# A change to a kernel

A Trainium2 kernel in raw Bass. Each change is traced through the code before it is run; then its result is given, and at the end why.

## The inputs

From the reference program:

~~~python
D_MODEL = 1024
BATCH = 1
SEQ = 1024
DEPTH = 1
D_MIX = D_MODEL
D_LRU = D_MIX // 2
D_SGU = D_MIX - D_LRU
LRU_HEADS = 8
LRU_HEAD_DIM = D_LRU // LRU_HEADS
CONV_WIDTH = 4
LRU_C = 8.0
SGU_HEADS = 8
SGU_HEAD_DIM = D_SGU // SGU_HEADS
CHUNK = 128
N_EXPERTS = 32
TOP_K = 4
D_EXPERT = D_MODEL
SWIGLU_ALPHA = 1.702
SWIGLU_LIMIT = 7.0
EXPERT_BLOCK = 128
EPS = 1e-6
kernel_name = 'hymba_style_rglru_sgu_moe_adaln_layer'
_drawn_inputs = setup_inputs
def setup_inputs(seed: int = 0) -> dict:
    key = jax.random.key(seed)
    ks = jax.random.split(key, 32)
    f32 = jnp.float32
    L = DEPTH
    def nrm(k, shape, scale):
        return jax.random.normal(k, shape, f32) * scale
    def gain(k, shape):
        return 1.0 + 0.1 * jax.random.normal(k, shape, f32)
    a0 = jax.random.uniform(ks[12], (L, D_LRU), f32, 0.9, 0.999)
    a_base = a0 ** (1.0 / LRU_C)
    lru_lambda = jnp.log(a_base) - jnp.log1p(-a_base)
    return {
        'x': nrm(ks[0], (BATCH, SEQ, D_MODEL), 1.0),
        'c': nrm(ks[1], (BATCH, D_MODEL), 1.0),
        'ada_w': nrm(ks[2], (L, D_MODEL, 6 * D_MODEL), 0.5 * D_MODEL ** -0.5),
        'ada_b': nrm(ks[3], (L, 6 * D_MODEL), 0.02),
        'norm1_g': gain(ks[4], (L, D_MODEL)),
        'w_in': nrm(ks[5], (L, D_MODEL, 2 * D_MIX), D_MODEL ** -0.5),
        'conv_w': nrm(ks[6], (L, CONV_WIDTH, D_LRU), CONV_WIDTH ** -0.5),
        'conv_b': nrm(ks[7], (L, D_LRU), 0.02),
        'lru_wr': nrm(ks[8], (L, LRU_HEADS, LRU_HEAD_DIM, LRU_HEAD_DIM), LRU_HEAD_DIM ** -0.5),
        'lru_br': nrm(ks[9], (L, D_LRU), 0.1),
        'lru_wi': nrm(ks[10], (L, LRU_HEADS, LRU_HEAD_DIM, LRU_HEAD_DIM), LRU_HEAD_DIM ** -0.5),
        'lru_bi': nrm(ks[11], (L, D_LRU), 0.1),
        'lru_lambda': lru_lambda,
        'sgu_ln_g': gain(ks[13], (L, D_SGU)),
        'sgu_ln_b': nrm(ks[14], (L, D_SGU), 0.02),
        'sgu_w': nrm(ks[15], (L, SGU_HEADS, CHUNK, CHUNK), 0.5 * CHUNK ** -0.5),
        'sgu_b': 1.0 + nrm(ks[16], (L, SGU_HEADS, CHUNK), 0.1),
        'gnorm_lru_g': gain(ks[17], (L, D_LRU)),
        'gnorm_sgu_g': gain(ks[18], (L, D_SGU)),
        'w_out': nrm(ks[19], (L, D_MIX, D_MODEL), D_MIX ** -0.5),
        'norm2_g': gain(ks[20], (L, D_MODEL)),
        'router_w': nrm(ks[21], (L, D_MODEL, N_EXPERTS), D_MODEL ** -0.5),
        'router_b': nrm(ks[22], (L, N_EXPERTS), 0.01),
        'exp_w_gu': nrm(ks[23], (L, N_EXPERTS, D_MODEL, 2 * D_EXPERT), D_MODEL ** -0.5),
        'exp_b_gu': nrm(ks[24], (L, N_EXPERTS, 2 * D_EXPERT), 0.02),
        'exp_w_down': nrm(ks[25], (L, N_EXPERTS, D_EXPERT, D_MODEL), D_EXPERT ** -0.5),
        'exp_b_down': nrm(ks[26], (L, N_EXPERTS, D_MODEL), 0.02),
        'final_g': gain(ks[27], (D_MODEL,)),
    }
def setup_inputs(seed=0):
    import zlib
    import numpy as np
    out = dict(_drawn_inputs(seed))
    spreads = {}
    factors = {'conv_b': 2.976,
     'lru_br': 7.272,
     'lru_bi': 4.824,
     'sgu_ln_g': 5.187,
     'sgu_ln_b': 50.203,
     'router_b': 4.954,
     'exp_b_gu': 8.0,
     'exp_b_down': 8.0,
     'sgu_b': 3.448}
    for name, (base, spread) in spreads.items():
        noise = np.random.default_rng([zlib.crc32(name.encode()), seed]).standard_normal(out[name].shape)
        drawn = base * np.exp(spread * noise) if base else spread * noise
        out[name] = __import__('jax').numpy.asarray(drawn.astype(out[name].dtype))
    for name, factor in factors.items():
        out[name] = (out[name] * factor).astype(out[name].dtype)
    return out
~~~

## The kernel

This version passes the check below. Parts that the changes do not touch are left out, as marked.

~~~python
from contextlib import ExitStack
import concourse.bass as bass
from concourse import mybir
F32 = mybir.dt.float32
BF16 = mybir.dt.bfloat16
I32 = mybir.dt.int32
ACT = mybir.ActivationFunctionType
ALU = mybir.AluOpType
AX = mybir.AxisListType
P = 128
D = 1024
S = 1024
KT = D // P
TT = S // P
BANK = 512
DL = 512
CT = DL // P
NE = 32
TOPK = 4
SLOTS = 128
NB = S // SLOTS
UNIT = 32
UMAX = SLOTS // UNIT
MAX_ITEMS = NE + S * TOPK // SLOTS
MAX_UNITS = NE + S * TOPK // UNIT
ROUND = float(2 ** 23)
# ... lines 27 to 30 left out
TRASH = SLOTS
SEMW = 16
# ... lines 33 to 40 left out
SH1, SC1, G1, SH2, SC2, G2 = (8 * i for i in range(6))
DENSE = [("ada", 0), ("ada", 1), ("ada", 2), ("ada", 3), ("win", 0), ("ada", 4), ("ada", 5), ("win", 1),
         ("ada", 6), ("ada", 7), ("win", 2), ("ada", 8), ("ada", 9), ("win", 3), ("ada", 10), ("ada", 11),
         ("wout", 0), ("wout", 1)]
DENSE_AT = {key: n for n, key in enumerate(DENSE)}
# ... lines 46 to 53 stand in the diff
TURNED_AFTER = {3: (0, 1, 2), 4: (3,), 5: (4,), 6: (5,), 7: (7,)}
def bank_jobs():
    jobs = [("cols", 0, "dve")]
    jobs += [("mod", j, "dve") for j in range(4)]
    jobs += [("zT", (k, th), "dve" if k % 2 else "act") for th in range(2) for k in range(KT)]
    jobs += [("xa", (m, th), "dve") for m in range(CT) for th in range(2)]
    jobs += [("g1row", q, "dve") for q in range(2)]
# ... lines 61 to 106 left out
BANKS = 8
# ... lines 108 to 115 left out
def build(nc, ins, out):
    x, c, ada_w, ada_b = ins["x"][0], ins["c"], ins["ada_w"][0], ins["ada_b"]
    w_in, w_out = ins["w_in"][0], ins["w_out"][0]
    w_gu, w_down = ins["exp_w_gu"][0], ins["exp_w_down"][0]
# ... lines 120 to 123 left out
    with ExitStack() as ctx:
        def sb(name, shape, dt=F32):
            return ctx.enter_context(nc.sbuf_tensor(name, shape, dt))
        def sem(name):
            return ctx.enter_context(nc.semaphore(name))
        big = sb("big", [P, 6, 4096])
        r1 = sb("r1", [P, 8192])
        r2 = sb("r2", [P, 16384])
        psum = ctx.enter_context(nc.psum_tensor("psum", [P, BANKS, BANK], F32))
# ... lines 133 to 150 left out
        router_s = s5[:, 2560:2816].rearrange("p (k e) -> p k e", k=KT)
        shift_w = s5[:, 2816:3072].rearrange("p (k e) -> p k e", k=KT)
        shift_sum = s5[:, 3072:3104]
        lgT_sb = s5[:, 3104:3360].rearrange("p (h n) -> p h n", h=2)
        zT = r1[:, :].rearrange("p (k n) -> p k n", k=KT)
# ... lines 156 to 163 left out
        z2T = r2[:, 4096:8192].rearrange("p (k n) -> p k n", k=KT)
        z_quarters = r2[:, 0:1024].rearrange("p (u n) -> p u n", u=UMAX)
        z_blocks = r2[:, 1024:2048].rearrange("p (u k n) -> p u k n", u=UMAX, k=KT)
        izT = r2[:, 2048:3072].rearrange("p (k n) -> p k n", k=KT)
        actT = r2[:, 3072:4096].rearrange("p (u k n) -> p u k n", u=UMAX, k=KT)
# ... lines 169 to 173 left out
        y_sb = r2[:, 6656:7680].rearrange("p (u n) -> p u n", u=UMAX)
        bias_rows = r2[:, 8192:8192 + 2 * BIAS]
        onehot = r2[:, 9728:10240].bitcast(BF16).rearrange("p (t n) -> p t n", t=TT)
        repeat = r2[:, 10240:10496].bitcast(BF16).rearrange("p (u i n) -> p u i n", u=UMAX, i=4)
        quarter_of = r2[:, 11008:11008 + LISTS * UMAX].bitcast(I32)
        gate_of = r2[:, 11392:11392 + LISTS * UMAX]
        iota_s = r2[:, 12288:13312]
        gate_tab = r2[:, 13312:14080].bitcast(BF16).rearrange("p (e t i) -> p e t i", e=NE, t=TT)
        consts_b = s5[:, 3840:4096].bitcast(BF16)
        rt = r2[:, 14592:16384]
        rank = rt[:, 1088:1344].rearrange("p (t e) -> p t e", t=TT)
# ... lines 185 to 191 stand in the diff
        prow = r2[:, 0:P]
        cols = sb("cols", [P, NROWS])
        cact = sb("cact", [P, KT])
        mod = sb("mod", [P, 48])
        scale1 = sb("scale1", [P, KT])
        affine2 = sb("affine2", [P, 2, KT])
        scale2 = affine2[:, 0, :]
        gacc = sb("gacc", [P, 2, 512])
        g1row = sb("g1row", [P, D])
# ... lines 201 to 208 left out
        bn2 = sb("bn2", [P, TT, 2])
        rb_rows = sb("rb_rows", [P, NE])
        g2_rows = sb("g2_rows", [P, 256])
        first6 = sb("first6", [P, TT, 6], BF16)
        ident_b = sb("ident_b", [P, TABLE], BF16)
# ... lines 214 to 220 stand in the diff
        slot_quarter = sb("slot_quarter", [P, 2, UMAX])
        quarter = sb("quarter", [P, 1])
        shift2 = sb("shift2", [P, 2, KT])
        cur6 = g1row[:, 384:408].bitcast(BF16).rearrange("p (t i) -> p t i", t=TT)
        lst_b = g1row[:, 408:411].bitcast(BF16)
        rows6 = g1row[:, 416:440].rearrange("p (u i) -> p u i", i=6)
        row_t = g1row[:, 440:452].rearrange("p (a u) -> p a u", a=3)
        gate_cur = g1row[:, 452:456]
        gather_idx = sb("gather_idx", [P, UMAX], I32)
        scatter_idx = sb("scatter_idx", [P, UMAX], I32)
# ... lines 231 to 273 left out
        bias_in = sem("bias_in")
# ... lines 275 to 280 left out
        items_filled = sem("items_filled")
        first_in = [sem(f"first_in{u}") for u in range(UMAX)]
        first_blocked = sem("first_blocked")
        first_made = [sem(f"first_made{c}") for c in range(2)]
        exp_made = sem("exp_made")
        top_made = sem("top_made")
# ... lines 287 to 292 stand in the diff
        hot_made = sem("hot_made")
        list_made = sem("list_made")
        list_read = sem("list_read")
        idx_made = sem("idx_made")
        rows_in = sem("rows_in")
# ... lines 298 to 320 left out
        fing_in = sem("fing_in")
        fin_sum = sem("fin_sum")
        fin_root = sem("fin_root")
        fin_rstd = sem("fin_rstd")
        fin_scaled = sem("fin_scaled")
# ... lines 326 to 332 stand in the diff
            with eng.If_lt(units, u + 1):
                eng.nop()
            with eng.Else():
                body()
                eng.nop()
        def bank_of(n):
            return psum[:, n % BANKS, :]
        def wait_drained(eng, n):
            who, count = drained_by(n)
            eng.wait_ge(act_drained if who == "act" else dve_drained, count)
        LAST_ACT = sum(j[2] == "act" for j in JOBS)
        LAST_DVE = sum(j[2] == "dve" for j in JOBS)
        def gu_slab(k):
            at = (k % 2) * 2048
            return big[:, SLOT_OF_PAIR[k // 2], at:at + 2048]
        def down_slab(f):
            at = (f % 4) * D
            return big[:, SLOT_OF_PAIR[4 + f // 4], at:at + D]
        def chunk_tile(q):
            if q < 8:
                return gu_slab(q)
            at = (q % 2) * 2048
# ... lines 355 to 362 stand in the diff
            for name, rows in PARAM_ROWS:
                src = ins[name]
                pat = {2: "a (r p) -> (a r) p", 3: "a w (r p) -> (a w r) p"}[len(src.shape)]
                sp_.dma_start(prow[ROW[name]:ROW[name] + rows, :], src.rearrange(pat, p=P)).then_inc(param_in, SEMW)
            for n, (kind, j) in enumerate(DENSE):
                if n == DENSE_SLOTS:
                    for t in range(TT):
                        sp_.dma_start(x_rows[:, t, :], x[t * P:(t + 1) * P, :]).then_inc(x_in[t], SEMW)
                if n >= DENSE_SLOTS:
                    old, i = DENSE[n - DENSE_SLOTS]
                    if old == "ada":
                        sp_.wait_ge(gemv_made, i + 1)
                    else:
                        last = ("v", TT - 1) if i == 3 else (("xa", "ya", "u")[i], (CT - 1, 1))
                        sp_.wait_ge(filled, JOB[last] + 1)
                w = {"ada": ada_w, "win": w_in, "wout": w_out}[kind]
                sp_.dma_start(ring((kind, j)), w[:, j * 512:(j + 1) * 512].rearrange("(k p) n -> p k n", p=P)
                              ).then_inc(dense_in[n % DENSE_SLOTS], SEMW)
            sp_.wait_ge(filled, JOB[("v", TT - 1)] + 1)
            for t in range(TT):
# ... lines 383 to 397 stand in the diff
                    sp_.wait_ge(gemv_made, 12)
                if q == 4:
                    sp_.wait_ge(filled, JOB[("ssq", (1, 1))] + 1)
                if q == 6:
                    sp_.wait_ge(filled, JOB[("wo", (TT - 1, 1))] + 1)
                    sp_.wait_ge(hs_out, SEMW * (2 + TT))
# ... lines 404 to 427 stand in the diff
                          ).then_inc(fing_in, SEMW)
            units = sp_.value_load(items_i[0:1, CUM_UNITS + NE - 1:CUM_UNITS + NE], min_val=NE, max_val=MAX_UNITS)
            sp_.wait_ge(acc_out, units * SEMW + SEMW * TT)
            for t in range(TT):
                sp_.dma_start(h_rows[:, t, :], acc_rows[t * P:(t + 1) * P, :]).then_inc(fin_in[t], SEMW)
            for t in range(TT):
                sp_.wait_ge(fin_made, t + 1)
                sp_.dma_start(out_rows[t * P:(t + 1) * P, :], h_rows[:, t, :]).then_inc(stored, SEMW)
            sp_.wait_ge(stored, SEMW * TT)
        @block.gpsimd
        def _(pool):
            chain = [0]
            def link(ins_):
                chain[0] += 1
                ins_.then_inc(pool_chain, 1)
                pool.wait_ge(pool_chain, chain[0])
            link(pool.memset(ident[:, :], 0.0))
            link(pool.affine_select(out=ident[:, :], in_=ident[:, :], compare_op=ALU.not_equal, fill=1.0, base=0,
# ... lines 446 to 448 left out
            link(pool.affine_select(out=before[:, :], in_=before[:, :], compare_op=ALU.is_gt, fill=0.0, base=0,
                                    pattern=[[1, P]], channel_multiplier=-1))
            link(pool.tensor_copy(before_b, before[:, :]))
            link(pool.tensor_copy(ones_b, ones[:, :]))
            link(pool.tensor_copy(ident_b[:, :], ident[:, 0:TABLE]))
# ... lines 454 to 456 left out
            link(pool.iota(iota_e[:, :], pattern=[[1, NE]], base=0, channel_multiplier=0,
                           allow_small_or_imprecise_dtypes=True))
            link(pool.iota(pidx[:, :], pattern=[[0, 1]], base=0, channel_multiplier=1,
# ... lines 460 to 475 left out
            pool.dma_start(wm_raw, ins["sgu_w"][0].rearrange("h t s -> t h s")).then_inc(wm_in, SEMW)
            for s in range(2):
                for bd, w in ((wr_bd, "lru_wr"), (wi_bd, "lru_wi")):
                    pool.dma_start(bd[64 * s:64 * s + 64, :, 64 * s:64 * s + 64],
                                   ins[w][0].rearrange("(c s) i o -> s i c o", s=2)[s]).then_inc(mixpar_in, SEMW)
# ... lines 481 to 483 left out
            for dst, src in ((ln_g, "sgu_ln_g"), (ln_b, "sgu_ln_b")):
                pool.dma_start(dst, ins[src].broadcast_to([P, DL])).then_inc(mixpar_in, SEMW)
            pool.dma_start(router_w, ins["router_w"][0].rearrange("(k p) e -> p k e", p=P)).then_inc(mixpar_in, SEMW)
            pool.wait_ge(const_made, 1)
            for rows in (hs_rows, acc_rows):
                pool.dma_start(rows[S:S + P, :].rearrange("p (a n) -> p a n", a=4),
                               zero[:, :].unsqueeze(1).broadcast_to([P, 4, 256])).then_inc(hs_out, SEMW)
            pool.wait_ge(filled, JOB[("zT", (KT - 1, 1))] + 1)
            pool.dma_start(g1row[:, :], ins["ada_b"][0:1, 2 * D:3 * D].broadcast_to([P, D])).then_inc(rowpar_in, SEMW)
            pool.dma_start(rb_rows[:, :], ins["router_b"].broadcast_to([P, NE])).then_inc(rowpar_in, SEMW)
# ... lines 494 to 510 left out
            pool.dma_start(shift2[:, :, :], shift_rows.rearrange("a (p k) -> p a k", k=KT)).then_inc(shift2_made, SEMW)
# ... lines 512 to 536 left out
            def gather(turn, step):
                pool.wait_ge(idx_made, turn + 1)
                pool.wait_ge(z_blocked, turn)
# ... lines 540 to 561 left out
            pool.wait_ge(items_ready, 1)
# ... lines 563 to 587 left out
            pool.wait_ge(rows_in, (total + 1) * (UMAX * SEMW))
        @block.scalar
        def _(act):
            chain = [0]
            def link(ins_):
                chain[0] += 1
                ins_.then_inc(act_chain, 1)
                act.wait_ge(act_chain, chain[0])
# ... lines 596 to 685 left out
            def turned(t):
# ... lines 687 to 689 left out
                at = (t % 4) * P
# ... lines 691 to 702 left out
            def modulate(turn, half):
                act.wait_ge(z_blocked, turn + 1)
# ... lines 705 to 718 left out
            act.wait_ge(first_blocked, 1)
# ... lines 720 to 723 left out
            for half in range(2):
                modulate_first(half, 1, UMAX).then_inc(z_made[half], 1)
            act.wait_ge(items_ready, 1)
# ... lines 727 to 752 left out
        def _(pe):
# ... lines 754 to 761 left out
            def mod_cols(j):
                b = open_bank("mod", j)
                pe.wait_ge(gemv_made, j + 1)
                for i in range(4):
                    last = pe.matmul(b[:, i:i + 1], gacc[:, j % 2, i * P:(i + 1) * P], ones[:, 0:1],
                                     start=(i == 0), stop=True, skip_group_check=True)
                last.then_inc(filled, 1)
# ... lines 769 to 772 left out
            def gate_2_row(q):
                b = open_bank("g2row", q)
                pe.wait_ge(gemv_made, 10 + q + 1)
                for i in range(2):
                    at = 32 * (2 * q + i)
                    last = pe.matmul(b[at:at + 32, 0:256], ones[:, 0:UNIT], gacc[:, q, 256 * i:256 * i + 256],
                                     start=True, stop=True, skip_group_check=True)
                last.then_inc(filled, 1)
            def project(name, key, m, th):
                b = open_bank(name, (m, th))
                w = ring(key)
                for k in range(KT):
                    last = pe.matmul(b, w[:, k, m * P:(m + 1) * P], zT[:, k, th * 512:(th + 1) * 512],
                                     start=(k == 0), stop=(k == KT - 1))
                last.then_inc(filled, 1)
# ... lines 788 to 790 left out
            pe.transpose(b[:, 0:NROWS], prow[0:NROWS, :], ident[0:NROWS, 0:NROWS]).then_inc(filled, 1)
            for j in range(4):
                mod_cols(j)
            for th in range(2):
                pe.wait_ge(x_scaled, 4 * th + 4)
                for k in range(KT):
                    b = open_bank("zT", (k, th))
                    for i in range(4):
                        last = pe.transpose(b[:, i * P:(i + 1) * P], x_rows[:, 4 * th + i, k * P:(k + 1) * P], ident[:, :])
                    last.then_inc(filled, 1)
            dense_ready(("win", 0))
            for who, drained in (("act", act_drained), ("dve", dve_drained)):
                pe.wait_ge(drained, drained_before(JOB[("zT", (KT - 1, 1))], who))
# ... lines 804 to 809 left out
            for q in range(2):
                b = open_bank("wm", q)
                for i in range(4):
                    last = pe.transpose(b[:, i * P:(i + 1) * P], wm_raw[:, 4 * q + i, :], ident[:, :])
                last.then_inc(filled, 1)
# ... lines 815 to 821 left out
            def sum_squares(grp, th):
                b = open_bank("ssq", (grp, th))
                if (grp, th) == (1, 0):
                    pe.wait_ge(squares, 2 * grp + th + 1)
                    for ct in range(CT):
                        last = pe.matmul(b, ones[:, :], lru_t[:, ct, th * 512:(th + 1) * 512],
                                         start=(ct == 0), stop=(ct == CT - 1))
                    last.then_inc(filled, 1)
# ... lines 830 to 854 left out
            def mix(t):
                pe.wait_ge(v_affine, t + 1)
                b = open_bank("mix", t)
                for hp in range(4):
                    for s in range(2):
                        h = 2 * hp + s
                        last = pe.matmul(b[64 * s:64 * s + 64, hp * P:(hp + 1) * P], v_rows[:, t, h * 64:(h + 1) * 64],
                                         wmT[:, h, :], start=(hp == 0), stop=True, skip_group_check=True)
                last.then_inc(filled, 1)
            for t in range(TT):
                b = open_bank("v", t)
                for k in range(KT):
                    last = pe.matmul(b, zT[:, k, t * P:(t + 1) * P], ring(("win", 3))[:, k, :],
                                     start=(k == 0), stop=(k == KT - 1))
                last.then_inc(filled, 1)
# ... lines 870 to 878 left out
            def turn_half(t, half):
                b = open_bank("z2T", (t, half))
                for k in range(4 * half, 4 * half + 4):
                    at = (k % 4) * P
                    last = pe.transpose(b[:, at:at + P], h_rows[:, t, k * P:(k + 1) * P], ident[:, :])
                last.then_inc(filled, 1)
# ... lines 885 to 888 left out
            def logits(th):
                b = open_bank("lgT", th)
                for half in range(2):
                    wait_drained(pe, JOB[("z2T", (4 * th + 3, half))])
                    for k in range(4 * half, 4 * half + 4):
                        for j in range(4):
                            last = pe.matmul(b[32 * j:32 * j + 32, 0:P], router_s[:, k, :], z2T[:, k, j * P:(j + 1) * P],
                                             start=(k == 0), stop=(k == KT - 1), skip_group_check=True)
                last.then_inc(filled, 1)
            def logits_by_token(th):
                b = open_bank("lg", th)
                wait_drained(pe, JOB[("lgT", th)])
                pe.transpose(b[:, 0:P], lgT_sb[:, th, :], ident[:, :]).then_inc(filled, 1)
            def rank_part(th):
                b = bank_of(JOB[("rank", 0)])
                for t in range(TT + 1):
                    for u in range(4 * th, min(t, 4 * th + 3) + 1):
                        last = pe.matmul(b[:, t * NE:(t + 1) * NE], before_b if u == t else ones_b, sel_b[:, u, :],
                                         start=(t == 0 and u == 0), stop=(u == min(t, TT - 1)), skip_group_check=True)
                return last
            for t in range(TT):
                for dh in range(2):
# ... lines 911 to 915 left out
                    for ct in range(2 * CT):
                        src = yaT if ct < CT else uT
                        last = pe.matmul(b, src[:, ct % CT, t * P:(t + 1) * P], ring(("wout", dh))[:, ct, :],
                                         start=(ct == 0), stop=(ct == 2 * CT - 1))
                    last.then_inc(filled, 1)
# ... lines 921 to 931 left out
                if t == 1:
                    b = open_bank("lbias", 0)
                    pe.wait_ge(shift_summed, 1)
                    pe.matmul(b[:, 0:NE], ones[:, :], shift_sum, start=True, stop=True).then_inc(filled, 1)
# ... lines 936 to 952 left out
            def make_list(n, release=None):
# ... lines 954 to 956 left out
                for t in range(TT):
                    values = first6[:, t, :] if isinstance(n, int) and n == 1 else cur6[:, t, :]
                    last = pe.matmul(psum[:, 6, 0:6], onehot[:, t, :], values,
                                     start=(t == 0), stop=(t == TT - 1), skip_group_check=True)
                    if t == 0 and release is not None:
                        last.then_inc(release, 1)
                last.then_inc(list_made, 1)
            def repeat_rows(n, release=None):
# ... lines 965 to 967 left out
                for u in range(UMAX):
                    ins_ = pe.matmul(psum[:, 7, 6 * u:6 * u + 6], repeat[:, u, :, :].rearrange("p i n -> p (i n)"),
                                     lst_b, start=(u == 0), stop=True, skip_group_check=True)
                    if u == 0 and release is not None:
                        ins_.then_inc(release, 1)
                ins_.then_inc(rows_repeated, 1)
# ... lines 974 to 989 stand in the diff
                pe.wait_ge(sem_, level)
            def gate_and_linear(u, half, release=None, first=False, between=None):
                for k in range(4 * half, 4 * half + 4):
                    if u == 0:
                        pe.wait_ge(w_arrived[k], SEMW if first else arrived)
                    rhs = gu_slab(k).rearrange("p (a n) -> p a n", a=2)
                    for j in range(4):
                        last = pe.matmul(psum[32 * j:32 * j + 32, u, :].rearrange("p (a n) -> p a n", a=2),
                                         izT[:, k, u * UNIT:(u + 1) * UNIT], rhs[:, :, 256 * j:256 * j + 256],
                                         start=(k == 0), stop=(k == KT - 1), skip_group_check=True)
                        if release is not None and k == 4 * half and j == 0:
                            last.then_inc(release, 1)
                    if between is not None:
                        between(k % 4)
                if half == 1:
                    last.then_inc(gu_made, 1)
            def down(u):
                for f in range(KT):
# ... lines 1008 to 1011 left out
                    if u == 0 and f % 2 == 0:
                        pe.wait_ge(w_arrived[8 + f // 2], arrived)
                    for i in range(4):
                        ins_ = pe.matmul(psum[32 * i:32 * i + 32, 4 + u % 2, 0:256],
                                         actT[:, u, f, :], down_slab(f)[:, 256 * i:256 * i + 256],
                                         start=(f == 0), stop=(f == KT - 1), skip_group_check=True)
                ins_.then_inc(dn_made, 1)
# ... lines 1019 to 1048 stand in the diff
                gate_and_linear(1, 0)
            def first_1b():
                gate_and_linear(1, 1)
            def first_2a():
                gate_and_linear(2, 0)
            def first_2b():
                gate_and_linear(2, 1)
            def first_3a():
                gate_and_linear(3, 0)
            def first_3b():
                gate_and_linear(3, 1)
# ... lines 1060 to 1072 left out
            last_item = pe.snap(total - 1)
            def gate_and_linear_of(g):
                pe.wait_ge(z_made[0], g + 1)
                gate_and_linear(0, 0)
                def first_3():
                    gate_and_linear(3, 0)
                def first_2():
                    gate_and_linear(2, 0)
# ... lines 1081 to 1115 left out
        def _(dve):
            chain = [0]
            def link(ins_):
                chain[0] += 1
                ins_.then_inc(dve_chain, 1)
                dve.wait_ge(dve_chain, chain[0])
# ... lines 1122 to 1262 left out
            def normalise_v(half):
# ... lines 1264 to 1272 left out
                for t in range(4 * half, 4 * half + 4):
                    dve.tensor_scalar(v_rows[:, t, :], v_rows[:, t, :], bn2[:, t, 0:1], rstd[:, t:t + 1],
                                      ALU.subtract, ALU.mult).then_inc(v_normed, 1)
            def gate_sgu(half):
                for t in range(4 * half, 4 * half + 4):
                    b = take("mix", t)
                    tmp = gacc[:, t % 2, :].rearrange("p (h t) -> p h t", h=4)
# ... lines 1280 to 1283 left out
                    dve.tensor_tensor(u, u, tmp, ALU.mult).then_inc(sgu_made, 1)
# ... lines 1285 to 1302 left out
            dve.tensor_reduce(shift_sum, shift_w.rearrange("p k e -> p e k"), AX.X, ALU.add).then_inc(shift_summed, 1)
# ... lines 1304 to 1313 left out
            def turned(t):
                b = take("z2T", (t, 1))
                at = (t % 4) * P
                dve.tensor_copy(z2T[:, 4:8, at:at + P], b.rearrange("p (k n) -> p k n", k=4)).then_inc(dve_drained, 1)
# ... lines 1318 to 1320 left out
            def select(th):
# ... lines 1322 to 1324 left out
                dve.tensor_tensor(lg36[:, tiles, 0:NE], b[:, 0:P].rearrange("p (t e) -> p t e", t=4),
                                  rstd[:, tiles].unsqueeze(2).broadcast_to([P, 4, NE]), ALU.mult).then_inc(dve_drained, 1)
# ... lines 1327 to 1339 left out
            for t in range(TT):
# ... lines 1341 to 1351 left out
                if t == 1:
                    b = take("lbias", 0)
                    dve.tensor_tensor(rb_rows[:, :], b[:, 0:NE], rb_rows[:, :], ALU.add).then_inc(dve_drained, 1)
# ... lines 1355 to 1369 left out
            before_of = b[:, 0:TT * NE].rearrange("p (t e) -> p t e", t=TT)
# ... lines 1371 to 1375 left out
            dve.tensor_tensor(onehot, iota_s[:, 0:SLOTS].unsqueeze(1).broadcast_to([P, TT, SLOTS]),
                              rank[:, :, 0:1].broadcast_to([P, TT, SLOTS]), ALU.is_equal).then_inc(hot_made, 1)
            link(dve.tensor_copy(run_off[:, :], b[:, TT * NE:(TT + 1) * NE]))
            link(dve.scalar_tensor_tensor(out=rank[:, :, 1:NE], in0=before_of[:, :, 1:NE], scalar=1.0,
                                          in1=sel_b[:, :, 1:NE], op0=ALU.add, op1=ALU.mult))
            def read_list(n):
                dve.wait_ge(list_made, n)
                dve.tensor_copy(lst_b, psum[:, 6, 0:6]).then_inc(list_read, 1)
            def rows_here(n, step):
                dve.wait_ge(rows_repeated, n)
                step(dve.tensor_copy(rows6, psum[:, 7, 0:6 * UMAX].rearrange("p (u i) -> p u i", i=6)))
                dve.sem_inc(rows_taken, 1)
            def make_idx(turn, step):
                step(dve.scalar_tensor_tensor(out=row_t[:, 0, :], in0=rows6[:, :, 0], scalar=float(4 * P),
# ... lines 1390 to 1392 left out
                dve.scalar_tensor_tensor(out=quarter_of[:, bass.ds(turn * UMAX, UMAX)], in0=row_t[:, 0, :],
                                         scalar=quarter[:, 0:1], in1=row_t[:, 1, :], op0=ALU.add, op1=ALU.add
                                         ).then_inc(idx_made, 1)
            def make_gates(turn, step):
                step(dve.tensor_tensor(row_t[:, 2, :], rows6[:, :, 4], rows6[:, :, 5], ALU.add))
                step(dve.tensor_tensor(gate_of[:, bass.ds(turn * UMAX, UMAX)], rows6[:, :, 3], row_t[:, 2, :], ALU.add))
            read_list(1)
            rows_here(1, link)
            make_idx(0, link)
# ... lines 1402 to 1429 stand in the diff
            link(dve.tensor_reduce(items_e, tmp, AX.X, ALU.add))
            link(dve.tensor_tensor(item_b, pidx[:, 0:1], items_b, ALU.subtract))
            link(dve.tensor_scalar(item_b, item_b, float(NB - 1), 0.0, ALU.min, ALU.max))
            link(dve.scalar_tensor_tensor(out=spare, in0=items_e, scalar=float(UMAX), in1=units_e,
                                          op0=ALU.mult, op1=ALU.subtract))
            link(dve.tensor_tensor(over, spare, items_e, ALU.subtract))
            link(dve.scalar_tensor_tensor(out=over, in0=over, scalar=0.0, in1=item_b, op0=ALU.max, op1=ALU.min))
            link(dve.tensor_tensor(less, spare, item_b, ALU.min))
            link(dve.tensor_tensor(less, less, over, ALU.add))
            link(dve.scalar_tensor_tensor(out=item_s, in0=item_b, scalar=float(UMAX), in1=less,
                                          op0=ALU.mult, op1=ALU.subtract))
            link(dve.tensor_scalar(item_s, item_s, float((NB - 1) * UMAX), 0.0, ALU.min, ALU.max))
# ... lines 1442 to 1444 left out
            link(dve.tensor_tensor(less, spare, item_b, ALU.is_gt))
            link(dve.tensor_tensor(next_b, spare, next_b, ALU.is_gt))
            link(dve.tensor_tensor(last_b, spare, last_b, ALU.is_gt))
            link(dve.tensor_tensor(less, less, next_b, ALU.add))
# ... lines 1449 to 1463 stand in the diff
                                       [:, bass.ds(e * (TT * 6), TT * 6)].rearrange("p (t i) -> p t i", t=TT))
            def make_onehot(turn):
                start = item_value(dve, IT_START, turn, 0, (NB - 1) * UMAX)
                e = item_value(dve, IT_E, turn, 0, NE - 1)
                slots = iota_s[:, bass.ds(start * UNIT, SLOTS)]
                ranks = rank.rearrange("p t e -> p (t e)")[:, bass.DynSlice(e, TT, step=NE)]
                current(e)
                dve.tensor_tensor(onehot, slots.unsqueeze(1).broadcast_to([P, TT, SLOTS]),
                                  ranks.unsqueeze(2).broadcast_to([P, TT, SLOTS]), ALU.is_equal).then_inc(hot_made, 1)
            def block_rows(turn):
                dve.wait_ge(rows_in, turn * (UMAX * SEMW))
                dve.wait_ge(z_made[0], turn)
                dve.wait_ge(z_made[1], turn)
                dve.transpose(z_blocks, z_quarters.rearrange("p u (n k) -> p u k n", k=KT)
# ... lines 1478 to 1494 left out
            with dve.Fori(0, total) as g:
                count_ = [0]
                def step(ins_):
                    count_[0] += 1
                    ins_.then_inc(dve_chain, 1)
# ... lines 1500 to 1507 stand in the diff
                    gate_u, lin_u = gate_sb[:, u % 2, :], lin_sb[:, u % 2, :]
                    dve.wait_ge(gu_made, prior + (u + 1))
                    dve.tensor_tensor(gate_u, psum[:, u, 0:256], bias_rows[:, bass.ds(bias_at, 256)], ALU.add
                                      ).then_inc(gate_biased, 1)
                    dve.scalar_tensor_tensor(out=lin_u, in0=psum[:, u, 256:512], scalar=1.0,
                                             in1=bias_rows[:, bass.ds(bias_at + 256, 256)], op0=ALU.add, op1=ALU.add
# ... lines 1514 to 1524 left out
                    dve.transpose(actT[:, u, :, :], act_sb[:, u % 2, :].rearrange("p (n k) -> p k n", k=KT)).then_inc(at_made, 1)
                def result(u):
                    dve.wait_ge(dn_made, prior + (u + 1))
                    dve.tensor_tensor(y_sb[:, u, :], psum[:, 4 + u % 2, 0:256],
                                      bias_rows[:, bass.ds(bias_at + 512, 256)], ALU.add).then_inc(dn_drained, 1)
# ... lines 1530 to 1536 stand in the diff
                def activate_2():
                    activate(2)
                    by_units(dve, units, 3, activate_3)
                def activate_1():
                    activate(1)
# ... lines 1542 to 1547 left out
                step(dve.tensor_copy(gate_cur, gate_of[:, bass.ds(g * UMAX, UMAX)]))
# ... lines 1549 to 1567 left out
_INS = ['x', 'c', 'ada_w', 'ada_b', 'norm1_g', 'w_in', 'conv_w', 'conv_b', 'lru_wr', 'lru_br', 'lru_wi', 'lru_bi',
        'lru_lambda', 'sgu_ln_g', 'sgu_ln_b', 'sgu_w', 'sgu_b', 'gnorm_lru_g', 'gnorm_sgu_g', 'w_out', 'norm2_g',
        'router_w', 'router_b', 'exp_w_gu', 'exp_b_gu', 'exp_w_down', 'exp_b_down', 'final_g']
def kernel(**inputs):
# ... lines 1572 to 1576 left out
    arrays, ins = {}, {}
    for name in _INS:
        a = _np.ascontiguousarray(inputs[name])
        arrays[f"in_{name}_dram"] = a
        ins[name] = nc.dram_tensor(f"in_{name}_dram", a.shape, _mybir.dt.from_np(a.dtype), kind="ExternalInput").ap()
# ... lines 1582 to 1585 left out
~~~

## The check

Each version is built for the chip and then run in the instruction-level simulator with its race detector on. The run must end, and the outputs must be finite and agree with the reference within bounds. A version can fail by a data race, a semaphore race, a deadlock, NaN or inf, wrong values, a read of memory that it has not written, or a refusal by the build. The simulator fills memory that was never written with NaN and refuses most reads of bytes that still belong to an earlier tile.

## Change 1, to the kernel above

~~~diff
--- before.py
+++ after.py
@@ -46,8 +46,11 @@
 DENSE_SLOTS = 4
 CHUNKS = 12
 SLOT_OF_PAIR = (2, 3, 4, 0, 1, 5)
-IT_E, IT_START, IT_UNITS, IT_BEFORE = range(4)
-CUM_ITEMS, CUM_UNITS = 4 * P, 4 * P + NE
+WORDS = 5
+IT_E, IT_START, IT_UNITS, IT_BEFORE, IT_PLACE = range(WORDS)
+WORD = 96
+CUM_ITEMS, CUM_UNITS, EXPERT_AT = WORDS * WORD, WORDS * WORD + NE, WORDS * WORD + 2 * NE
+KEY = 64.0
 TABLE = MAX_ITEMS + 8
 BIAS = 768
 LISTS = MAX_ITEMS + 3
@@ -185,7 +188,7 @@
         before_b = consts_b[:, 0:P]
         ones_b = consts_b[:, P:2 * P]
         sel_b = consts_b[:, 2 * P:2 * P + TT * NE].rearrange("p (t e) -> p t e", t=TT)
-        items_i = rt[0:1, 0:CUM_UNITS + NE].bitcast(I32)
+        items_i = rt[0:1, 0:EXPERT_AT + NE].bitcast(I32)
         ident = sb("ident", [P, P])
         ones = sb("ones", [P, P])
         before = lru_t[:, 0, 0:P]
@@ -214,7 +217,10 @@
         run_off = g1row[:, 0:32]
         it_f = g1row[:, 32:352].rearrange("p (i e) -> p i e", i=10)
         it_c = g1row[:, 352:368]
-        it_b = g1row[:, 368:370].bitcast(BF16)
+        it_b = g1row[:, 368:371].bitcast(BF16)
+        it_p = g1row[:, 460:468]
+        placed = g1row[:, 472:504].bitcast(BF16)
+        at_place = g1row[:, 512:576]
         pidx = sb("pidx", [P, 1])
         iota_e = sb("iota_e", [P, NE])
         tokpart = sb("tokpart", [P, TT, 3])
@@ -287,6 +293,8 @@
         sel_made = sem("sel_made")
         rsum_made = sem("rsum_made")
         gates_made = sem("gates_made")
+        places_made = sem("places_made")
+        places_filled = sem("places_filled")
         item_f_made = sem("item_f_made")
         items_ready = sem("items_ready")
         w_arrived = [sem(f"w_arrived{q}") for q in range(CHUNKS)]
@@ -326,7 +334,7 @@
         fin_made = sem("fin_made")
         stored = sem("stored")
         def item_value(eng, what, g, low, high):
-            return eng.value_load(items_i[0:1, bass.ds(g + what * P, 1)], min_val=low, max_val=high)
+            return eng.value_load(items_i[0:1, bass.ds(g + what * WORD, 1)], min_val=low, max_val=high)
         def item_count(eng):
             return eng.value_load(items_i[0:1, CUM_ITEMS + NE - 1:CUM_ITEMS + NE], min_val=NE, max_val=MAX_ITEMS)
         def by_units(eng, units, u, body):
@@ -355,8 +363,8 @@
             return big[:, SLOT_OF_PAIR[q // 2], at:at + 2048].rearrange("p (k n) -> p k n", k=2)
         def chunk_source(e, q):
             if q < 8:
-                return w_gu[e].rearrange("(p k) n -> k p n", k=KT)[q]
-            return w_down[e].rearrange("(p k) n -> p k n", k=KT)[:, 2 * (q - 8):2 * (q - 8) + 2, :]
+                return w_gu[bass.ds(e, 1)].rearrange("o (p k) n -> k (o p) n", k=KT)[q]
+            return w_down[bass.ds(e, 1)].rearrange("o (p k) n -> (o p) k n", k=KT)[:, 2 * (q - 8):2 * (q - 8) + 2, :]
         block = ctx.enter_context(nc.Block())
         @block.sync
         def _(sp_):
@@ -383,15 +391,15 @@
                 sp_.dma_start(h_rows[:, t, :], x[t * P:(t + 1) * P, :]).then_inc(xr_in[t], SEMW)
             def load_chunk(e, q):
                 sp_.dma_start(chunk_tile(q), chunk_source(e, q)).then_inc(w_arrived[q], SEMW)
-            def bias_in_rows(e):
-                at = (e % 2) * BIAS
+            def bias_in_rows(e, place):
+                at = (place % 2) * BIAS
                 for j in range(4):
                     rows = bias_rows[32 * j:32 * j + 32, at:at + BIAS]
                     sp_.dma_start(rows[:, 0:512].rearrange("p (a n) -> p a n", a=2),
-                                  ins["exp_b_gu"][0, e:e + 1, :].rearrange("o (a n) -> o a n", a=2)
+                                  ins["exp_b_gu"][0, bass.ds(e, 1), :].rearrange("o (a n) -> o a n", a=2)
                                   [:, :, 256 * j:256 * j + 256].broadcast_to([UNIT, 2, 256])).then_inc(bias_in, SEMW)
                     sp_.dma_start(rows[:, 512:768],
-                                  ins["exp_b_down"][0, e:e + 1, 256 * j:256 * j + 256].broadcast_to([UNIT, 256])
+                                  ins["exp_b_down"][0, bass.ds(e, 1), 256 * j:256 * j + 256].broadcast_to([UNIT, 256])
                                   ).then_inc(bias_in, SEMW)
             for q in range(CHUNKS):
                 if q == 0:
@@ -404,24 +412,25 @@
                 if q == 8:
                     for u in range(UMAX):
                         sp_.wait_ge(first_in[u], SEMW)
-                    bias_in_rows(0)
+                    bias_in_rows(0, 0)
                 if q == 10:
                     sp_.wait_ge(gates_made, 1)
                 load_chunk(0, q)
             sp_.wait_ge(items_ready, 1)
-            for e in range(1, NE):
-                done = sp_.value_load(items_i[0:1, CUM_ITEMS + e - 1:CUM_ITEMS + e], min_val=1, max_val=MAX_ITEMS)
+            for place in range(1, NE):
+                e = sp_.value_load(items_i[0:1, EXPERT_AT + place:EXPERT_AT + place + 1], min_val=0, max_val=NE - 1)
+                done = sp_.value_load(items_i[0:1, CUM_ITEMS + place - 1:CUM_ITEMS + place], min_val=1, max_val=MAX_ITEMS)
                 for q in range(CHUNKS):
                     if q % 4 == 0:
                         sp_.wait_ge(freed[q // 4], done)
                     load_chunk(e, q)
                     if q == 3:
-                        sp_.wait_ge(bias_in, SEMW * 8 * e)
-                        if e >= 2:
-                            used = sp_.value_load(items_i[0:1, CUM_UNITS + e - 2:CUM_UNITS + e - 1],
+                        sp_.wait_ge(bias_in, SEMW * 8 * place)
+                        if place >= 2:
+                            used = sp_.value_load(items_i[0:1, CUM_UNITS + place - 2:CUM_UNITS + place - 1],
                                                   min_val=1, max_val=MAX_UNITS)
                             sp_.wait_ge(dn_drained, used)
-                        bias_in_rows(e)
+                        bias_in_rows(e, place)
             total = item_count(sp_)
             sp_.wait_ge(freed[1], total)
             sp_.dma_start(final_g, ins["final_g"].rearrange("(a n) -> a n", a=1).broadcast_to([P, D])
@@ -974,16 +983,16 @@
             loaded = [pe.alloc_register(f"loaded{i}") for i in range(3)]
             units = pe.alloc_register("units")
             before_ = pe.alloc_register("before_")
-            expert = pe.alloc_register("expert")
+            place = pe.alloc_register("place")
             arrived = pe.alloc_register("arrived")
             level = pe.alloc_register("level")
             def load_word(turn, i):
-                pe.reg_load(loaded[i], items_i[0:1, bass.ds(turn + (IT_E, IT_UNITS, IT_BEFORE)[i] * P, 1)])
+                pe.reg_load(loaded[i], items_i[0:1, bass.ds(turn + (IT_PLACE, IT_UNITS, IT_BEFORE)[i] * WORD, 1)])
             def begin_item():
-                pe.reg_alu(expert, loaded[0], 0, ALU.max)
+                pe.reg_alu(place, loaded[0], 0, ALU.max)
                 pe.reg_alu(units, loaded[1], 1, ALU.max)
                 pe.reg_alu(before_, loaded[2], 0, ALU.max)
-                pe.reg_mul(arrived, expert, SEMW)
+                pe.reg_mul(arrived, place, SEMW)
                 pe.reg_add(arrived, arrived, SEMW)
             def wait_unit(sem_, n):
                 pe.reg_add(level, before_, n)
@@ -1019,30 +1028,26 @@
             make_list(1)
             pe.wait_ge(tables_made, 1)
             repeat_rows(1)
-            def make_items(k):
-                if k == 1:
-                    pe.wait_ge(item_f_made, 1)
-                    for i in range(4):
-                        last = pe.matmul(psum[0:1, 5, i * P:i * P + TABLE], it_b[:, i:i + 1], ident_b[:, 0:TABLE],
-                                         start=(i == 0), stop=True, skip_group_check=True)
-                    last.then_inc(items_filled, 1)
-            def load_first(k):
-                if k == 0:
-                    pe.wait_ge(items_ready, 1)
-                    load_word(0, 0)
-                if k == 1:
-                    load_word(0, 1)
-                    load_word(0, 2)
-                if k == 2:
-                    begin_item()
-                    load_word(1, 0)
-                if k == 3:
-                    load_word(1, 1)
-                    load_word(1, 2)
+            def make_places():
+                pe.wait_ge(places_made, 1)
+                pe.matmul(psum[:, 5, 0:2 * NE], ones_b[0:NE, :], placed[0:NE, :], start=True, stop=True,
+                          skip_group_check=True).then_inc(places_filled, 1)
+            def make_items():
+                pe.wait_ge(item_f_made, 1)
+                for i in range(WORDS):
+                    last = pe.matmul(psum[0:1, 5, i * WORD:i * WORD + TABLE], it_b[:, i:i + 1], ident_b[:, 0:TABLE],
+                                     start=(i == 0), stop=True, skip_group_check=True)
+                last.then_inc(items_filled, 1)
             pe.wait_ge(first_made[0], 1)
-            gate_and_linear(0, 0, first=True, between=make_items)
+            gate_and_linear(0, 0, first=True, between=lambda k: make_places() if k == 0 else None)
             pe.wait_ge(first_made[1], 1)
-            gate_and_linear(0, 1, first=True, between=load_first)
+            gate_and_linear(0, 1, first=True, between=lambda k: make_items() if k == 2 else None)
+            pe.wait_ge(items_ready, 1)
+            for i in range(3):
+                load_word(0, i)
+            begin_item()
+            for i in range(3):
+                load_word(1, i)
             for half in range(2):
                 pe.wait_ge(z_made[half], 1)
             def first_1a():
@@ -1402,28 +1407,50 @@
             def block_first(u):
                 dve.wait_ge(first_in[u], SEMW)
                 return dve.transpose(z_blocks[:, u, :, :], z_quarters[:, u, :].rearrange("p (n k) -> p k n", k=KT))
-            count, nitem, cum, mask, tmp, zero_e, nunit, cumu, own = (it_f[:, i, :] for i in range(9))
+            key, nitem, cum, mask, tmp, zero_e, nunit, cumu, own, spot = (it_f[:, i, :] for i in range(10))
             (item_e, item_s, item_u, item_j, items_b, units_b, units_e, items_e, item_b, spare, over, next_b, last_b,
-             less) = (it_c[:, i:i + 1] for i in range(14))
+             less) = (it_c[:, i:i + 1] for i in (0, 1, 2, 3, 5, 6, 7, 8, 9, 10, 11, 12, 13, 14))
+            item_p = it_c[:, 4:5]
+            units_p, key_p, less_p, low_p, place_p = (it_p[:, i:i + 1] for i in range(5))
             dve.wait_ge(exp_made, 2)
             link(dve.tensor_reduce(rsum, ex4, AX.X, ALU.add))
             dve.reciprocal(rsum, rsum).then_inc(rsum_made, 1)
             link(dve.memset(zero_e, 0.0))
-            for number, size in ((nitem, SLOTS), (nunit, UNIT)):
-                link(dve.tensor_scalar(number, run_off[:, :], 1.0 / size, 0.5 - 0.25 / size, ALU.mult, ALU.add))
+            def at_least_one(number, count, size):
+                link(dve.tensor_scalar(number, count, 1.0 / size, 0.5 - 0.25 / size, ALU.mult, ALU.add))
                 link(dve.tensor_scalar(number, number, ROUND, None, ALU.add))
                 link(dve.tensor_scalar(number, number, -ROUND, 1.0, ALU.add, ALU.max))
+            at_least_one(nunit, run_off[:, :], UNIT)
+            link(dve.scalar_tensor_tensor(out=key, in0=nunit, scalar=KEY, in1=iota_e[:, :], op0=ALU.mult, op1=ALU.subtract))
+            link(dve.memset(key[:, 0:1], KEY * KEY * KEY))
+            link(dve.tensor_tensor(tmp, key, ident[:, 0:NE], ALU.mult))
+            link(dve.tensor_reduce(key_p, tmp, AX.X, ALU.add))
+            link(dve.tensor_tensor(tmp, nunit, ident[:, 0:NE], ALU.mult))
+            link(dve.tensor_reduce(units_p, tmp, AX.X, ALU.add))
+            link(dve.tensor_scalar(mask, key, key_p, None, ALU.is_gt))
+            link(dve.tensor_reduce(less_p, mask, AX.X, ALU.add))
+            link(dve.tensor_scalar(low_p, less_p, -2.0, float(2 * NE - 1), ALU.mult, ALU.add))
+            link(dve.scalar_tensor_tensor(out=place_p, in0=less_p, scalar=2.0, in1=low_p, op0=ALU.mult, op1=ALU.min))
+            link(dve.tensor_scalar(spot, iota_e[:, :], place_p, None, ALU.is_equal))
+            dve.tensor_scalar(placed[:, 0:NE], spot, units_p, None, ALU.mult)
+            dve.tensor_scalar(placed[:, NE:2 * NE], spot, pidx[:, 0:1], None, ALU.mult).then_inc(places_made, 1)
+            block_first(0).then_inc(first_blocked, 1)
+            dve.wait_ge(places_filled, 1)
+            link(dve.tensor_copy(at_place, psum[:, 5, 0:2 * NE]))
+            nunit = at_place[:, 0:NE]
+            at_least_one(nitem, nunit, UMAX)
             link(dve.tensor_tensor_scan(cum, nitem, zero_e, 0.0, ALU.add, ALU.add))
             link(dve.tensor_tensor_scan(cumu, nunit, zero_e, 0.0, ALU.add, ALU.add))
             link(dve.tensor_scalar(mask, cum, pidx[:, 0:1], None, ALU.is_le))
-            link(dve.tensor_reduce(item_e, mask, AX.X, ALU.add))
-            link(dve.tensor_scalar(item_e, item_e, float(NE - 1), None, ALU.min))
-            block_first(0).then_inc(first_blocked, 1)
+            link(dve.tensor_reduce(item_p, mask, AX.X, ALU.add))
+            link(dve.tensor_scalar(item_p, item_p, float(NE - 1), None, ALU.min))
             link(dve.tensor_tensor(tmp, mask, nitem, ALU.mult))
             link(dve.tensor_reduce(items_b, tmp, AX.X, ALU.add))
             link(dve.tensor_tensor(tmp, mask, nunit, ALU.mult))
             link(dve.tensor_reduce(units_b, tmp, AX.X, ALU.add))
-            link(dve.tensor_scalar(own, iota_e[:, :], item_e, None, ALU.is_equal))
+            link(dve.tensor_scalar(own, iota_e[:, :], item_p, None, ALU.is_equal))
+            link(dve.tensor_tensor(tmp, own, at_place[:, NE:2 * NE], ALU.mult))
+            link(dve.tensor_reduce(item_e, tmp, AX.X, ALU.add))
             link(dve.tensor_tensor(tmp, own, nunit, ALU.mult))
             link(dve.tensor_reduce(units_e, tmp, AX.X, ALU.add))
             link(dve.tensor_tensor(tmp, own, nitem, ALU.mult))
@@ -1449,15 +1476,17 @@
             link(dve.tensor_tensor(less, less, last_b, ALU.add))
             link(dve.tensor_scalar(item_u, less, -1.0, float(UMAX), ALU.mult, ALU.add))
             link(dve.tensor_scalar(item_u, item_u, 1.0, float(UMAX), ALU.max, ALU.min))
-            dve.tensor_copy(it_b, it_c[:, 0:4]).then_inc(item_f_made, 1)
+            dve.tensor_copy(it_b[:, 0:WORDS], it_c[:, 0:WORDS]).then_inc(item_f_made, 1)
             for u in range(1, UMAX):
                 ins_ = block_first(u)
             ins_.then_inc(z_blocked, 1)
             dve.wait_ge(items_filled, 1)
             link(dve.tensor_copy(items_i[0:1, CUM_ITEMS:CUM_ITEMS + NE], cum[0:1, :]))
             link(dve.tensor_copy(items_i[0:1, CUM_UNITS:CUM_UNITS + NE], cumu[0:1, :]))
-            dve.tensor_copy(items_i[0:1, 0:4 * P].rearrange("o (i g) -> o i g", i=4)[:, :, 0:TABLE],
-                            psum[0:1, 5, 0:4 * P].rearrange("o (i g) -> o i g", i=4)[:, :, 0:TABLE]).then_inc(items_ready, 1)
+            link(dve.tensor_copy(items_i[0:1, EXPERT_AT:EXPERT_AT + NE], at_place[0:1, NE:2 * NE]))
+            dve.tensor_copy(items_i[0:1, 0:WORDS * WORD].rearrange("o (i g) -> o i g", i=WORDS)[:, :, 0:TABLE],
+                            psum[0:1, 5, 0:WORDS * WORD].rearrange("o (i g) -> o i g", i=WORDS)[:, :, 0:TABLE]
+                            ).then_inc(items_ready, 1)
             dve.wait_ge(items_ready, 1)
             def current(e):
                 return dve.tensor_copy(cur6[:, :, :], gate_tab.rearrange("p e t i -> p (e t i)")
@@ -1500,8 +1529,8 @@
                     dve.wait_ge(dve_chain, g * STEPS + (base + count_[0]))
                 units = dve.to_reg(item_value(dve, IT_UNITS, g, 1, UMAX))
                 prior = item_value(dve, IT_BEFORE, g, 0, MAX_UNITS)
-                e = item_value(dve, IT_E, g, 0, NE - 1)
-                bias_at = dve.snap((e % 2) * BIAS)
+                place = item_value(dve, IT_PLACE, g, 0, NE - 1)
+                bias_at = dve.snap((place % 2) * BIAS)
                 block_rows(g + 1)
                 make_onehot(g + 3)
                 def activate(u):
@@ -1530,7 +1559,7 @@
                     dve.wait_ge(dn_drained, prior + (u + 1))
                     dve.scalar_tensor_tensor(out=y_sb[:, u, :], in0=y_sb[:, u, :], scalar=gate_cur[:, u:u + 1],
                                              in1=g2_rows[:, :], op0=ALU.mult, op1=ALU.mult).then_inc(y_made, 1)
-                dve.wait_ge(bias_in, e * (8 * SEMW) + 8 * SEMW)
+                dve.wait_ge(bias_in, place * (8 * SEMW) + 8 * SEMW)
                 activate(0)
                 def activate_3():
                     activate(3)
~~~

### Trace

1. The hunks, in order.
- Constants: WORDS 5, WORD 96, IT_PLACE, EXPERT_AT, KEY.
- `items_i` ends at EXPERT_AT + NE.
- `g1row`: `it_b` is now 368:371, with new `it_p` 460:468, `placed` 472:504 (64 bf16) and `at_place` 512:576.
- New semaphores `places_made` and `places_filled`.
- `item_value` steps by WORD.
- `chunk_source` and `bias_in_rows` take a dynamic expert; SP loops over places.
- PE: `expert` becomes `place`; a new matmul `make_places` writes bank 5, `make_items` moves to the second half at k == 2, and the word loads follow it.
- DVE: sort keys, `placed`, `at_place`, the `item_p` to `item_e` lookup, five words copied, and place-based bias parity and waits.

2. Table sizes. MAX_ITEMS = 32 + 32 = 64, so TABLE = 72. Five words at stride 96 end at 480. CUM_ITEMS = 480, CUM_UNITS = 512, EXPERT_AT = 544, and the end is 576. The old end was 4·128 + 64 = 576, the same span, below `rank` at 1088. In PSUM the last word covers 384..455, under 512.

3. `g1row`. `it_c` ends at 368, `it_b` at 371 and `cur6` starts at 384. `gate_cur` ends at 456, `it_p` at 468 and `placed` runs 472..504. None of the printed views overlap. The sixth bf16 of `it_b` is never written, but only `it_b[:, 0:WORDS]` is filled and only `i < 5` is read.

4. Is the place a permutation? Keys are `64*nunit - e`, distinct because e < 32; key 0 is forced to 262144. For partition p < 32 the product with `ident` selects the partition's own key and units. `less_p` is the rank in descending order, and place = min(2r, 63 − 2r). Rank 0 gives 0, 1 gives 2, 15 gives min(30, 33) = 30, 16 gives min(32, 31) = 31, 31 gives 1. Evens and odds are each used once, and expert 0 is at place 0, which matches `load_chunk(0, q)` and `bias_in_rows(0, 0)`. For p ≥ 32, key_p = 0 and 32 keys exceed it, so place is −1 and `spot` is zero; the matmul takes only `0:NE` anyway.

5. Precision. Units are at most 32, expert numbers at most 31 and the before counts at most 160, all exact in bf16. `at_least_one(nitem, nunit, 4)`: 1 gives 0.6875, rounded to 1; 4 gives 1.4375, to 1; 5 gives 1.6875, to 2. That is a ceiling.

6. Column unpack: the tuple (0,1,2,3,5,...,14) has 14 entries for 14 names, and `item_p` is column 4 = IT_PLACE. `items_i[EXPERT_AT...]` is filled from `at_place[0:1, NE:2*NE]` before the increment of `items_ready`. SP reads it after `sp_.wait_ge(items_ready, 1)`.

7. Is there a deadlock? PE stands at `places_made` after `first_made[0]` and `w_arrived[0]`. DVE increments `places_made` before `block_first(0)`, with no wait on PE inside that stretch. `block_first(0)` needs `first_in[0]`, from a gather. DVE then waits on `places_filled`; PE needs `first_made[0]`, from ACT after `first_blocked`, which DVE has already raised. `make_items` waits for `item_f_made`, which needs only `places_filled`. The cycle does not form in the printed lines.

8. Bank 5. `make_places` writes 0:64 in all quadrants with start. DVE copies it out with `link`, and `item_f_made` comes later in that chain, so `make_items` cannot overtake the read. Its i = 0 start clears quadrant 0's bits and i > 0 lands in other columns, where clear bits mean overwrite, as the Trainium skill's PSUM page states. DVE reads the result after `items_filled`. The earlier drain of bank 5 is in left-out lines.

9. `placed` is written by two DVE instructions, with the increment on the second. VectorE is strict FIFO, and both read linked `spot` and `units_p`. PE's wait on `places_made` covers them.

10. SP and consumers by place. For place 1, `done` = CUM_ITEMS[0], and `bias_in` waits for 128. For place 2, `used` = CUM_UNITS[0], before parity 0 is overwritten. For place 31, `used` is entry 29. PE's `arrived` = 16·place + 16, and DVE waits for place·128 + 128. The counts agree. With `"o (p k) n -> k (o p) n"` and o = 1, the row stride is unchanged.

11. Operands of the new matmul: `ones_b[0:NE, :]` as lhsT and `placed[0:NE, :]` as rhs, K = 32, M = 128, N = 64, both bf16, a legal shape. Who owns `ones_b` at this moment? `consts_b = s5[:, 3840:4096].bitcast(BF16)` and `ones_b = consts_b[:, P:2 * P]`, so it occupies fp32 columns 3904:3968 of `s5`. The definition of `s5` is left out; its extent of 4096 and its name match `big[:, 5, :]`.

12. Which load lands there? For q = 11, `SLOT_OF_PAIR[5]` = 5 and at = (11 % 2)·2048 = 2048, so the destination is `big[:, 5, 2048:4096]`, covering 3904:3968. Chunk 11 of expert 0 therefore overwrites `ones_b` with down weights. Only `if q == 10: sp_.wait_ge(gates_made, 1)` guards it, plus the earlier waits for `first_in[u]` and the filled counts.

13. Does `gates_made` imply that the new matmul has read? Its increment is in left-out lines. In the printed DVE code, `rsum_made` is raised before the key arithmetic, and no `gates_made` increment stands in the replaced stretch. The natural producer is the gate-table builder on another engine, fed by `rsum_made`. That path asks nothing of `places_made` or `places_filled`. Meanwhile DVE must run some fifteen linked instructions before `places_made`, and PE also needs `first_made[0]`.

14. Could another wait close it? PE's reads of `ones_b` in `rank_part` precede the selection results and so precede the gates; that covered the old uses. In the old version the late matmul `make_items` used `ident_b`, a separate `sb` tile outside slot 5. The new matmul is a late reader of a constant in slot 5. `w_arrived[0]` orders PE after chunk 0 only, and nothing printed makes SP wait for `places_filled`. No line found orders chunk 11's write after the read of `ones_b`.

15. Weighing. The arithmetic, counts, banks and waits elsewhere hold. The fault is the unordered pair: PE reads `s5[0:32, 3904:3968]` in `make_places` while the DMA of chunk 11 writes it. If the DMA lands first, the units per place are garbage, but the race detector would meet the unordered access first. The remaining doubt is the unseen place of the `gates_made` increment and the unseen alias of `s5`. The forecast is a data race on `ones_b`.

Verdict before the run: it fails with a data race (chance of passing: 17 in 100).

### Result

The version failed with a data race.

~~~text
RaceCondition: Single-core race (core 0)
WRITE(big) without proper synchronization with prior op READ(big) which is PE instruction #774, but this WRITE is only synchronized with PE instructions through #769. The current op is SDMA packets on HWDGE queue of SP (qSPDynamicHW) engines 0,1,2,3,4,5,6,7,8,9,10,11,12,13,14,15 (#64 on engine 0).
Prior Instruction I-6004 :  PE Matmult wait:S[places_made]>=1 out=[dt.float32@psum_set+2560:[[4096, 128], [1, 64]]] in=[dt.bfloat16@g1row_set+944:[[2048, 32], [1, 64]], dt.bfloat16@big_set+48768:[[49152, 32], [1, 128]]] start_tensor_calc=True stop_tensor_calc=True tile_size=(32, 128) tile_position=(0, 0)  update:S[places_filled]++1
Current Instruction I-140 :  SP DMACopy out=[dt.float32@big_set+22528:[[24576, 128], [1, 2048]]] in=[dt.float32@in_exp_w_down_dram_set+6144:[[8192, 128], [1, 2048]]] queue=qSPDynamicHW mode=Copy oob_is_err=True cce_op=AluOpType.bypass single_packet=False ant_dge_precooked=True  update:S[w_arrived11]+=16
~~~

## Trying a fix

Steps 11 to 15 found it. The PE read at bf16 48768 is fp32 24384, `ones_b` in slot 5; I-140, counted on `w_arrived11`, writes 2048 columns from 22528. PE #774 lies beyond #769. SP must wait for `places_filled` before chunk 11.

~~~diff
--- before.py
+++ after.py
@@ -416,4 +416,6 @@
                 if q == 10:
                     sp_.wait_ge(gates_made, 1)
+                if q == 11:
+                    sp_.wait_ge(places_filled, 1)
                 load_chunk(0, q)
             sp_.wait_ge(items_ready, 1)
~~~

The matmul itself increments `places_filled`, so chunk 11 is issued only after `ones_b` has been read. Up to that matmul PE needs `w_arrived[0]` but no chunk 11, and no printed DVE step before `places_made` needs it either, so a cycle is unlikely. The semaphore rises once and never falls. The remaining risk is a second fault hidden behind this one, such as an unprinted view of `g1row` over the new columns. Chance of passing: 83 in 100.

The patched version passed the check.

The run confirms that one wait on `places_filled` before chunk 11 closes the race and builds no deadlock; the patched version was not run on a chip. This cures the fault and keeps the whole change. Given up is the freedom of chunk 11 to run ahead of the places matmul; chunk 10 keeps it. What SP issues after chunk 11 loses nothing, because it already waits for `items_ready`, which DVE raises only after its own wait on `places_filled`. A copy of the ones outside slot 5 would also do, at the price of space.

## Why change 1 failed

A buffer may be overwritten only by a write that is ordered after every read of the old contents. Here the reader is PE and the writer is a DMA that SP issues, so the read's completion must reach SP, directly or through other waits, before it issues the DMA; the race detector checks this order. In the passing kernel the late matmul `make_items` read `ident_b`, a tensor of its own, and the printed `ones_b` reader, `rank_part`, was likely covered by the waits before chunk 10. The Trainium skill's architecture page calls unsynchronised concurrent access to the same memory a real hazard, so a chip could read weights instead of ones and get wrong places.

The trace in hindsight. The forecast was right, by the true cause. Step 11 and the conclusions of steps 12 and 14 decided it, and the patched version's pass bears them out.

Four slips. Step 3, "The sixth bf16 of `it_b` is never written": the Pool DMA into `g1row[:, :]` wrote those bytes. Step 9, "both read linked `spot` and `units_p`": the second instruction reads `spot` and `pidx`. Step 12, "Only `if q == 10`...": its list omits the printed waits on `gemv_made` and `hs_out`. Step 14, "PE's reads of `ones_b` in `rank_part` precede the selection results": `rank_part` reads `sel_b[:, u, :]`, itself a selection result, so it follows the selection, and the printed lines do not show that it precedes the gates.

Step 11 guessed that `s5` is slot 5, and the message confirms it. Steps 13 and 14 rested on the unseen `gates_made` increment; the message confirms that SP's waits did not cover the new matmul.

To carry over. When a change gives a constant a later reader, find the buffer beneath it and the next load into that buffer, and check that the load is ordered after the new read, directly or through other waits, and not only after the old ones.
